# A change to a kernel

A Trainium2 kernel in raw Bass. Each change is traced through the code before it is run; then its result is given, and at the end why.

## The inputs

From the reference program:

~~~python
D_MODEL = 1024
BATCH = 1
SEQ = 512
DEPTH = 1
DEC_BATCH = 8
DEC_SEQ = 4
PAST_LEN = 4096
PAGE_SIZE = 128
N_META = 16
D_CONV = D_MODEL // 2
CONV_W = 31
N_HEADS = 8
HEAD_DIM = 64
D_ATTN = N_HEADS * HEAD_DIM
IDX_HEADS = 8
IDX_DIM = 64
TOP_K_MAX = 256
N_BUCKETS = 32
MAX_EXACT = N_BUCKETS // 2
REL_MAX_DIST = 128
D_FF = 2816
FFN_CONV_W = 3
Q_BLOCK = 64
EPS = 1e-6
ATTN_SCALE = HEAD_DIM ** -0.5
IDX_SCALE = (IDX_HEADS * IDX_DIM) ** -0.5
N_IN = 2 * D_CONV + 3 * D_ATTN + IDX_HEADS * IDX_DIM + IDX_DIM + IDX_HEADS + 2 * D_MODEL
kernel_name = 'hybrid_conformer_dsa_convffn_step'
_drawn_inputs = setup_inputs
def setup_inputs(seed: int = 0) -> dict:
    key = jax.random.key(seed)
    ks = jax.random.split(key, 32)
    n_pages = PAST_LEN // PAGE_SIZE
    n_used = DEC_BATCH * n_pages
    n_pool = n_used + n_used // 4
    def nrm(k, shape, s):
        return jax.random.normal(k, shape, jnp.float32) * s
    return {
        'x_prompt': nrm(ks[0], (BATCH, SEQ, D_MODEL), 1.0),
        'x_sample': nrm(ks[1], (DEC_BATCH, DEC_SEQ, D_MODEL), 1.0),
        'cache_k': nrm(ks[2], (DEPTH, n_pool, PAGE_SIZE, N_HEADS, HEAD_DIM), 1.0),
        'cache_v': nrm(ks[3], (DEPTH, n_pool, PAGE_SIZE, N_HEADS, HEAD_DIM), 1.0),
        'cache_idx_k': nrm(ks[4], (DEPTH, n_pool, PAGE_SIZE, IDX_DIM), 1.0),
        'page_table': jax.random.permutation(ks[5], n_pool)[:n_used].reshape(DEC_BATCH, n_pages).astype(jnp.int32),
        'state_conv': nrm(ks[6], (DEPTH, DEC_BATCH, CONV_W - 1, D_CONV), 0.5),
        'state_ffn_conv': nrm(ks[7], (DEPTH, DEC_BATCH, FFN_CONV_W - 1, D_FF), 1.0),
        'meta_tokens': nrm(ks[8], (N_META, D_MODEL), 1.0),
        'g_attn_norm': 1.0 + nrm(ks[9], (DEPTH, D_MODEL), 0.02),
        'w_in': nrm(ks[10], (DEPTH, D_MODEL, N_IN), D_MODEL ** -0.5),
        'conv_w': nrm(ks[11], (DEPTH, CONV_W, D_CONV), CONV_W ** -0.5),
        'conv_b': nrm(ks[12], (DEPTH, D_CONV), 0.02),
        'conv_ln_g': 1.0 + nrm(ks[13], (DEPTH, D_CONV), 0.02),
        'conv_ln_b': nrm(ks[14], (DEPTH, D_CONV), 0.02),
        'w_a_out': nrm(ks[15], (DEPTH, D_CONV, D_MODEL), D_CONV ** -0.5),
        'q_norm_g': 1.0 + nrm(ks[16], (DEPTH, HEAD_DIM), 0.02),
        'k_norm_g': 1.0 + nrm(ks[17], (DEPTH, HEAD_DIM), 0.02),
        'rel_bias': nrm(ks[18], (N_BUCKETS, N_HEADS), 0.5),
        'w_b_out': nrm(ks[19], (DEPTH, D_ATTN, D_MODEL), D_ATTN ** -0.5),
        'w_o': nrm(ks[20], (DEPTH, D_MODEL, D_MODEL), D_MODEL ** -0.5),
        'g_ffn_norm': 1.0 + nrm(ks[21], (DEPTH, D_MODEL), 0.02),
        'w_up': nrm(ks[22], (DEPTH, D_MODEL, 2 * D_FF), D_MODEL ** -0.5),
        'ffn_conv_w': nrm(ks[23], (DEPTH, FFN_CONV_W, D_FF), FFN_CONV_W ** -0.5),
        'ffn_conv_b': nrm(ks[24], (DEPTH, D_FF), 0.02),
        'w_down': nrm(ks[25], (DEPTH, D_FF, D_MODEL), D_FF ** -0.5),
    }
def setup_inputs(seed=0):
    import zlib
    import numpy as np
    out = dict(_drawn_inputs(seed))
    spreads = {}
    factors = {'conv_b': 4.132,
     'conv_ln_g': 6.946,
     'conv_ln_b': 8.0,
     'q_norm_g': 8.0,
     'k_norm_g': 8.15,
     'g_ffn_norm': 2.707,
     'ffn_conv_b': 5.733,
     'rel_bias': 3.137}
    for name, (base, spread) in spreads.items():
        noise = np.random.default_rng([zlib.crc32(name.encode()), seed]).standard_normal(out[name].shape)
        drawn = base * np.exp(spread * noise) if base else spread * noise
        out[name] = __import__('jax').numpy.asarray(drawn.astype(out[name].dtype))
    for name, factor in factors.items():
        out[name] = (out[name] * factor).astype(out[name].dtype)
    return out
~~~

## The kernel

This version passes the check below. Parts that the changes do not touch are left out, as marked.

~~~python
from contextlib import ExitStack
import numpy as np
import concourse.bass as bass
from concourse import mybir
F32 = mybir.dt.float32
F16 = mybir.dt.float16
I32 = mybir.dt.int32
U32 = mybir.dt.uint32
ALU = mybir.AluOpType
ACT = mybir.ActivationFunctionType
AX = mybir.AxisListType
D_MODEL, SEQ, DEC_BATCH, DEC_SEQ = 1024, 512, 8, 4
PAST_LEN, PAGE_SIZE, N_META = 4096, 128, 16
D_CONV, CONV_W, N_HEADS, HEAD_DIM = 512, 31, 8, 64
IDX_DIM, TOP_K, N_BUCKETS, REL_MAX_DIST = 64, 256, 32, 128
# ... lines 16 to 18 left out
NS = DEC_BATCH * DEC_SEQ
NPR = SEQ + N_META
T = NS + NPR
HALF = T // 2
P = 128
NT = -(-T // P)
ROWS = [min(P, T - P * r) for r in range(NT)]
KM = D_MODEL // P
KC = D_CONV // P
NF = D_FF // P
KEEP_PROMPT = min(TOP_K, NPR // 4)
KEEP_SAMPLE = TOP_K
# ... lines 31 to 33 left out
JT = PAST_LEN // P
# ... lines 35 to 43 left out
COL_A, COL_G, COL_Q, COL_K, COL_V = 0, 512, 1024, 1536, 2048
COL_QI, COL_KW, COL_GA, COL_GB = 2560, 3072, 3144, 4168
KW = IDX_DIM + N_HEADS
# ... lines 47 to 61 left out
def shape_constants():
    pack = np.zeros((P, PACK_W), np.float32)
    part = np.arange(P)
# ... lines 65 to 75 left out
    put("iota16", np.tile(np.arange(16), (P, 1)))
# ... lines 77 to 81 left out
    put("pos", np.tile(np.arange(TOP_K), (P, 1)))
    row, key = np.arange(NS)[:, None], np.arange(NS)[None, :]
# ... lines 84 to 105 left out
class InOrder:
    def __init__(self, engine, own):
        self.engine, self.own, self.count = engine, own, {}
    def __call__(self, instruction, sem=None, free=False):
# ... lines 110 to 116 left out
        self.count[id(sem)] = self.count.get(id(sem), 0) + 1
        if not free:
            self.engine.wait_ge(sem, self.count[id(sem)])
# ... lines 120 to 123 left out
def build_in(nc, IN, OUT, ctx):
# ... lines 125 to 127 left out
        return nc.dram_tensor(name, shape, dt, kind="Internal").ap()
# ... lines 129 to 134 left out
    class Place:
        def __init__(self, at, size):
            self.at, self.end = at, at + size
        def __call__(self, name, shape, dt=F32):
            n = int(np.prod(shape[1:])) * (2 if dt == F16 else 4)
            t = nc.alloc_sbuf_tensor_at(name, shape, dt, offset=self.at)
            self.at += -(-n // 32) * 32
            assert self.at <= self.end, (name, self.at, self.end)
            return t
    fixed = Place(region(16128), 16128)
    XN = region(KM * T * 4)
    WR = region(2 * 16384)
    LONG = region(17920 + 10240 + 11232 + 33600)
    QKT, VN, IDX, ATT = LONG, LONG + 17920, LONG + 28160, LONG + 39392
    M1 = region(KM * T * 4)
    SGB = region(KM * T * 4)
    SEL = region(4 * T * 4)
    SA = region(26700)
# ... lines 153 to 158 left out
    page_i, page_idx, pagef = fixed("page_i", [P, DEC_BATCH], I32), fixed("page_idx", [P, DEC_BATCH], I32), fixed("pagef", [P, DEC_BATCH])
    gather_row = fixed("gather_row", [P, DEC_BATCH, 8], I32)
    bitsS, bitsP = fixed("bitsS", [P, 4], I32), fixed("bitsP", [P, 16], I32)
# ... lines 162 to 167 left out
    def C(name, n=P):
        a, b = PACK[name]
        return pack[0:n, a:b]
# ... lines 171 to 174 left out
    xnT = Place(XN, KM * T * 4)("xnT", [P, KM, T])
# ... lines 176 to 178 left out
    qT, kT = q("qT", [P, KC, T]), q("kT", [P, KC, T])
    vnat = Place(VN, 10240)("vnat", [P, NT, 512])
# ... lines 181 to 188 left out
    q = Place(M1, 2 * KM * T * 4)
    rows_conv, rows_ffn, rows_norm = q("rows_conv", [34, D_CONV]), q("rows_ffn", [4, D_FF]), q("rows_norm", [2, D_MODEL])
    toep_hot, toep_row = q("toep_hot", [N_BUCKETS + 1, TOEP + P - 1]), q("toep_row", [N_HEADS, TOEP + P - 1])
    q = Place(ATT, 33600)
# ... lines 193 to 199 stand in the diff
    hT = q("hT", [P, KC, T])
    sig = q("sig", [P, T])
    stn = q("stn", [120, 2, 512])
    cvo = q("cvo", [120, 512])
    q = Place(ATT, 33600)
    toep = q("toep", [P, N_HEADS, TOEP])
    lg = [q(f"lg{i}", [P, T]) for i in range(2)]
    pr = [q(f"pr{i}", [P, T]) for i in range(2)]
    pT = q("pT", [P, NT, P])
    q = Place(M1, KM * T * 4)
    m1 = q("m1", [P, KM, T])
# ... lines 211 to 221 stand in the diff
    qdup = nc.alloc_sbuf_tensor_at("qdup", [NS, N_HEADS, 2, IDX_DIM], F32, offset=q.at)
    srel = [q(f"srel{i}", [P, T]) for i in range(2)]
    nat = [q(f"nat{i}", [P, 512]) for i in range(2)]
    natsq = q("natsq", [P, 512])
    kinat = q("kinat", [P, NT, IDX_DIM + KW])
    q = Place(SA, 26700)
# ... lines 228 to 262 left out
    offj = st(72, JT)
    thr_need = st(104, 2 * NS)
    scan_base, scan_tot = st(168, NS), st(200, NS)
    cntS, needS, nold = st(232), st(233), st(234)
    cntP, posP, needP = st(236, 4), st(240, 4), st(244, 4)
    mxs, sums, rinv, posS, eqtot = st(248, 2), st(250, 2), st(252, 2), st(254), st(255)
# ... lines 269 to 272 left out
    TB = nc.alloc_psum_tensor("TB", [P, 2, 512], F32)
    UB = nc.alloc_psum_tensor("UB", [P, 2, 512], F32)
    w_in = IN["w_in"][0].rearrange("(k p) n -> p k n", p=P)
    w_up = IN["w_up"][0].rearrange("(k p) n -> p k n", p=P)
    w_dn = IN["w_down"][0].rearrange("(k p) n -> p k n", p=P)
# ... lines 278 to 285 stand in the diff
    w_o = IN["w_o"][0].rearrange("(k p) n -> p k n", p=P)
    blocks += [(f"wo{i}", KM, 512, [(0, 512, w_o[:, :, 512 * i:512 * i + 512])]) for i in range(2)]
    blocks += [(f"up{i}", KM, 512, [(0, 256, w_up[:, :, 256 * i:256 * i + 256]),
# ... lines 289 to 297 stand in the diff
    products += [("dn", n) for n in range(KM)]
    turn = {key: i for i, key in enumerate(products)}
    def block_of(key):
        kind, i = key
        if kind in ("ga", "gb", "wo"):
            return f"{kind}{i // 4}"
        if kind in ("ua", "ub"):
# ... lines 305 to 307 left out
    for key in products:
# ... lines 309 to 318 left out
    names = """cols_ready cols_done toep_ready toep_done toep_scr toep_loaded x_sq x_scaled x_trans xn_done
        qi_nat qk_nat qk_sq nat_trans nat_done t1_ready t1_done kw_nat w_diag q_stored
        ki_page ki_trans ki_done sc_ready sc_done newsc_ready seg_ready seg_done newcol_done
        pi_ready pi_relu pi_acc cnt_ready bis_ready diag_ready bcast_ready rank_ready rank_mm
        hot_ready cmp_ready cmp_free list_ready list_stored list_loaded q_row qb_loaded qk_done hot_free
        sig_done glu_done stn_loaded st_ready st_done cvo_ready cvo_done cvo_stored conv_done ln_sq ln_mm ln_ready silu_done
        g_gate at_logit at_max at_exp at_prob at_trans at_pT at_pv at_o
# ... lines 326 to 332 stand in the diff
    s_ksel = [sem("s_ksel0"), sem("s_ksel1")]
# ... lines 334 to 338 left out
    def tiles(r):
        return P * r, ROWS[r]
    def att_tile(r):
        t0, n = tiles(r)
# ... lines 343 to 352 left out
    def ready(eng, key):
        eng.wait_ge(g_ready, turn[key] + 1)
    def freed(eng, key):
        eng.wait_ge(g_freed[turn[key] % 2], turn[key] // 2 + 1)
    def bank(key):
        return G[turn[key] % 2], (g_freed[turn[key] % 2], turn[key] // 2 + 1)
    X_PIECES = sum(len(x_rows(r)) for r in range(NT))
    CONV_ROWS = [(GLU - EXT, GLU, ())]
    for first in range(0, DEC_BATCH, 3):
        group = range(first, min(first + 3, DEC_BATCH))
# ... lines 363 to 379 stand in the diff
        x = small[:, :].rearrange("p (q v c) -> p q v c", q=4, v=3)
        step(dve.scalar_tensor_tensor(row_list[:, :, :], x[:, :, 0, :], float(PAGE_SIZE), x[:, :, 2, :], ALU.mult, ALU.add), S["list_ready"])
        step(dve.scalar_tensor_tensor(tok_list[:, :, :], x[:, :, 1, :], float(PAGE_SIZE), x[:, :, 2, :], ALU.mult, ALU.add), S["list_ready"])
    def out_rows(eng, prompt, decode, src, done, which):
        for r in which:
# ... lines 385 to 388 left out
            else:
                a = P * r - NS
                eng.dma_start(prompt[a:a + ROWS[r]], x[0:ROWS[r]]).then_inc(done, 16)
    block = ctx.enter_context(nc.Block())
    @block.sync
    def _(sp):
# ... lines 395 to 399 left out
        for dst, src in ((rows_norm[0:1, :], IN["g_attn_norm"]), (rows_norm[1:2, :], IN["g_ffn_norm"]),
# ... lines 401 to 404 left out
            sp.dma_start(dst, src).then_inc(s_rows, 16)
# ... lines 406 to 421 left out
    def _(pe):
# ... lines 423 to 432 left out
        def natural(key, n):
            r = key[1]
            t0, rows = tiles(r)
            out, w = begin(key), weights(key, KM, n)
            pe.wait_ge(S["xn_done"], r + 1)
            for k in range(KM):
                last = pe.matmul(out[0:rows, 0, 0:n], xnT[:, k, t0:t0 + rows], w[:, k, :], start=(k == 0), stop=(k == KM - 1))
            last.then_inc(g_ready, 1)
        def transposed(key, k, n, c, x):
            out, w = begin(key), weights(key, k, n)
            for i, (a, b) in enumerate(halves()):
                for j in range(k):
                    last = pe.matmul(out[:, i, 0:b - a], w[:, j, c:c + P], x[:, j, a:b], start=(j == 0), stop=(j == k - 1))
            last.then_inc(g_ready, 1)
        def transpose_nat(i, r):
            rows = ROWS[r]
            if i >= 1:
                pe.wait_ge(S["nat_done"], i)
            for c in range(KC):
                last = pe.transpose(TB[:, 0, c * P:c * P + rows], nat[i % 2][0:rows, c * P:(c + 1) * P], ident[0:rows, 0:rows])
            last.then_inc(S["nat_trans"], 1)
# ... lines 454 to 462 left out
        pe.wait_ge(S["relpad_done"], 1)
# ... lines 464 to 479 left out
        for r in range(NT):
# ... lines 481 to 484 left out
            if r == 1:
                pe.wait_ge(S["q_dup"], 1)
# ... lines 487 to 495 left out
        for r in range(NT):
            rows = ROWS[r]
            freed(pe, ("kw", r))
            pe.wait_ge(S["t1_done"], r + 1)
            pe.transpose(TB[:, 1, 0:rows], kinat[0:rows, r, 0:2 * IDX_DIM], ident[0:rows, 0:rows]).then_inc(S["t1_ready"], 1)
        pe.wait_ge(S["w_diag"], 1)
        pe.wait_ge(S["t1_done"], NT + 1)
        pe.matmul(TB[:, 1, 0:8 * NS], ones[0:NS, :], junk[0:NS, 0:8 * NS], start=True, stop=True).then_inc(S["t1_ready"], 1)
        pe.wait_ge(S["t1_done"], NT + 2)
# ... lines 505 to 514 left out
        def key_scores(b):
# ... lines 516 to 531 stand in the diff
            last = pe.matmul(TB[0:NS, h % 2, h // 2 * NS:(h // 2 + 1) * NS], qiT[lo:lo + 64, h // 2, 0:NS], kiT[lo:lo + 64, 0:NS], start=True, stop=True)
        last.then_inc(S["newsc_ready"], 1)
        pe.wait_ge(S["sc_done"], 2 * DEC_BATCH)
        for jj in range(8):
            src = scoreT[:, :, :].rearrange("p t j -> p (t j)")[:, jj::JT // SEGS]
            last = pe.transpose(UB[:, jj // 4, (jj % 4) * P:(jj % 4 + 1) * P], src, ident)
        last.then_inc(S["seg_ready"], 1)
        pe.wait_ge(S["newsc_done"], 1)
        pe.matmul(TB[:, 0, 0:NS], C("place", NS), newsc[:, :], start=True, stop=True).then_inc(S["newcol_ready"], 1)
        pe.wait_ge(S["seg_done"], 1)
        pe.wait_ge(S["newcol_done"], 1)
        for i in range(4 * N_HEADS):
            r, h = 1 + i // N_HEADS, i % N_HEADS
            t0, rows, seen, _ = att_tile(r)
            if i >= 2:
                pe.wait_ge(S["pi_relu"], i - 1)
            buf, lo = (TB, UB)[i % 2], 64 * (h % 2)
# ... lines 549 to 555 left out
        def search_sums(key):
            for _ in range(bis_after.get(key, 0)):
                i = searched[0]
                pe.wait_ge(S["cnt_ready"], i + 1)
                pe.matmul(TB[:, 1, 0:1], C("segsum"), cntS, start=True, stop=True).then_inc(S["bis_ready"], 1)
                searched[0] += 1
        for kind, base in (("q", NT), ("k", 2 * NT)):
            for r in range(NT):
                natural((kind, r), 512)
                search_sums((kind, r))
                i = base + r - 1
# ... lines 567 to 596 stand in the diff
        pe.matmul(TB[:, 1, 64:64 + 2 * NS], ones[0:NS, :], diag, start=True, stop=True).then_inc(S["bcast_ready"], 1)
# ... lines 598 to 603 left out
        for i in range(2 * KC):
            if i >= 1:
                pe.wait_ge(S["st_done"], i)
            pe.transpose(TB[:, 0, 0:120], stn[:, i // KC, (i % KC) * P:(i % KC + 1) * P], ident[0:120, 0:120]).then_inc(S["st_ready"], 1)
        pe.wait_ge(S["st_done"], 2 * KC)
        freed(pe, ("a", KC - 1))
        for i, (a, b, _) in enumerate(CONV_ROWS):
            if i >= 1:
                pe.wait_ge(S["cvo_done"], i)
# ... lines 613 to 620 stand in the diff
            pe.wait_ge(S["conv_done"] if stage == 0 else S["ln_sq"], KC)
            for i, (a, b) in enumerate(halves()):
                for c in range(KC):
                    src = hT[:, c, a:b] if stage == 0 else gluT[:, c, a:b]
                    last = pe.matmul(UB[:, i, 0:b - a], ones, src, start=(c == 0), stop=(c == KC - 1))
            last.then_inc(S["ln_mm"], 1)
        pe.wait_ge(S["silu_done"], KC)
        for n in range(KM):
            transposed(("ya", n), KC, D_MODEL, n * P, hT)
        def logits(a):
            r, h = a // N_HEADS, a % N_HEADS
            t0, rows, seen, _ = att_tile(r)
            out, lo = begin(("at", a)), 64 * (h % 2)
# ... lines 634 to 638 left out
        def weighted_sum(a):
            r, h = a // N_HEADS, a % N_HEADS
            t0, rows, _, _ = att_tile(r)
# ... lines 642 to 651 left out
            lo = 64 * (h % 2)
# ... lines 653 to 657 left out
        for h in range(N_HEADS):
            lo = 64 * (h % 2)
# ... lines 660 to 669 left out
        pe.wait_ge(S["newhot_loaded"], 16)
        pe.wait_ge(S["relpad_done"], 2)
        for g in range(2):
# ... lines 673 to 692 left out
            pe.matmul(UB[:, 0, 304:336], C("spread", NS)[:, rows], newneg[:, :], start=True, stop=True).then_inc(S["grp_lt"], 1)
# ... lines 694 to 720 left out
        for n in range(KM):
            out, w = begin(("wo", n)), weights(("wo", n), KM, 512)
            for i, (a, b) in enumerate(halves()):
                for k in range(KM):
                    last = pe.matmul(out[:, i, 0:b - a], w[:, k, (n % 4) * P:(n % 4 + 1) * P], m1[:, k, a:b], start=(k == 0), stop=(k == KM - 1))
                    for r in range(NT if k == 0 else 0):
                        t0, rows = tiles(r)
# ... lines 728 to 751 left out
        def out_trans(n):
# ... lines 753 to 755 left out
            for r in range(NT):
                t0, rows = tiles(r)
# ... lines 758 to 765 left out
    def _(dve):
        step = InOrder(dve, S["dv_own"])
# ... lines 768 to 780 left out
        step(dve.tensor_copy(relpad[:, 120:128], relb[0:N_BUCKETS, :]), S["relpad_done"])
# ... lines 782 to 788 left out
        def xn_out(r):
            t0, rows = tiles(r)
# ... lines 791 to 794 left out
        for r in range(NT):
# ... lines 796 to 800 left out
            step(dve.tensor_scalar(xnat[0:rows, r, :], xnat[0:rows, r, :], y, None, ALU.mult), S["x_scaled"])
# ... lines 802 to 807 stand in the diff
            step(dve.tensor_scalar(ws[0:rows, r, :], kinat[0:rows, r, 2 * IDX_DIM:], IDX_SCALE, None, ALU.mult))
        wsq = ws[0:NS, 0, :].unsqueeze(1).unsqueeze(3).to_broadcast([NS, DEC_BATCH, N_HEADS, DEC_SEQ])
        own = C("own", NS).rearrange("p (b h q) -> p b h q", b=DEC_BATCH, h=N_HEADS)
        step(dve.tensor_tensor(junk[0:NS, 0:8 * NS].rearrange("p (b h q) -> p b h q", b=DEC_BATCH, h=N_HEADS), own, wsq, ALU.mult), S["w_diag"])
        for b in range(DEC_BATCH):
# ... lines 813 to 822 stand in the diff
        for a in range(2):
            src = TB[0:NS, a, 0:4 * NS].rearrange("p (h k) -> p h k", k=NS)
            step(dve.scalar_tensor_tensor(j3[:, a::2, :], src, 0.0, ws[0:NS, 0, a::2].unsqueeze(2).to_broadcast([NS, N_HEADS // 2, NS]), ALU.max, ALU.mult))
        step(dve.tensor_reduce(spare[0:NS, 0:NS], j3.rearrange("p h k -> p k h"), AX.X, ALU.add))
        step(dve.tensor_tensor(newsc[:, :], spare[0:NS, 0:NS], C("newmask", NS), ALU.add), S["newsc_done"])
        dve.wait_ge(S["newcol_ready"], 1)
        step(dve.tensor_scalar(segS[:, 1024:], TB[:, 0, 0:NS], C("unplaced"), None, ALU.add), S["newcol_done"])
        dve.wait_ge(S["seg_done"], 1)
        for i in range(4 * N_HEADS):
            r, h = 1 + i // N_HEADS, i % N_HEADS
            _, rows, seen, u0 = att_tile(r)
            acc = sel[0:rows, r - 1, NS:NS + seen]
# ... lines 835 to 884 stand in the diff
            if kind in "qk":
                t0, rows = tiles(r)
                item = s + NT
                src, free = bank(key)
# ... lines 889 to 898 left out
                dst = nat[item % 2][0:rows, :].rearrange("p (h d) -> p h d", d=64)
                step(dve.tensor_tensor(dst, src[0:rows, 0, :].rearrange("p (h d) -> p h d", d=64), y.unsqueeze(2).to_broadcast([rows, 8, 64]), ALU.mult), free)
                gain = g64[0:rows, "qk".index(kind), :].unsqueeze(1).to_broadcast([rows, 8, 64])
                step(dve.tensor_tensor(dst, dst, gain, ALU.mult), S["qk_nat"])
            if kind == "g":
# ... lines 904 to 907 left out
                if r == 0:
                    for c in range(KC):
                        step(dve.memset(gluT[:, c, 0:EXT], 0.0))
                dve.tensor_tensor(decode, a3[:, 0, 0:NS].rearrange("p (b e) -> p b e", b=DEC_BATCH),
                                  sig[:, 0:NS].rearrange("p (b e) -> p b e", b=DEC_BATCH), ALU.mult)
# ... lines 913 to 921 stand in the diff
            at_thr, rank = junk[0:rows, 0:seen], srel[0][0:rows, 0:seen]
            step(dve.tensor_scalar(at_thr, sc, thr, None, ALU.is_equal))
            step(dve.tensor_tensor_scan(rank, at_thr, at_thr, 0.0, ALU.add, ALU.max))
            step(dve.scalar_tensor_tensor(rank, rank, needP[0:rows, r - 1:r], at_thr, ALU.is_le, ALU.mult))
            step(dve.scalar_tensor_tensor(rank, sc, thr, rank, ALU.is_gt, ALU.add))
            step(dve.tensor_scalar(sc, rank, 1.0, BIG, ALU.subtract, ALU.mult), S["prompt_mask"])
        step(dve.tensor_copy(thr_need[:, 0:1], bitsS[:, 0:1].bitcast(F32)))
        step(dve.tensor_copy(thr_need[:, 1:2], needS), S["pair_ready"])
        dve.wait_ge(S["pick_ready"], 1)
# ... lines 931 to 965 left out
        tbi, tci, tai = (x[:, :].bitcast(I32) for x in (tb, tc, ta))
# ... lines 967 to 986 stand in the diff
        for c in range(KC):
# ... lines 988 to 990 left out
            for k in range(CONV_W):
                a, b = gluT[:, c, k:k + NPR], ext[:, :, k:k + DEC_SEQ]
                if k == 0:
                    dve.tensor_scalar(hT[:, c, NS:], a, w[:, 0:1], w[:, 31:32], ALU.mult, ALU.add).then_inc(S["x_var"], 1)
                    step(dve.tensor_scalar(dec, b, w[:, 0:1], w[:, 31:32], ALU.mult, ALU.add))
                else:
                    dve.wait_ge(S["x_var"], CONV_W * c + k)
                    dve.scalar_tensor_tensor(hT[:, c, NS:], a, w[:, k:k + 1], hT[:, c, NS:], ALU.mult, ALU.add).then_inc(S["x_var"], 1)
# ... lines 999 to 1016 left out
        def at_max(a):
            r, h = a // N_HEADS, a % N_HEADS
            _, rows, seen, u0 = att_tile(r)
# ... lines 1020 to 1027 left out
        def at_prob(a):
            r = a // N_HEADS
            _, rows, seen, _ = att_tile(r)
            dve.wait_ge(S["at_exp"], a + 1)
            one = rinv[0:rows, a % 2:a % 2 + 1]
# ... lines 1033 to 1035 left out
        def key_product(i):
            g, b, qq = i // 16, i // 4, i % 4
# ... lines 1038 to 1068 left out
            step(dve.tensor_scalar(negs[:, 0:TOP_K], C("pos"), nolds, -BIG, ALU.is_ge, ALU.mult))
# ... lines 1070 to 1122 left out
    def _(act):
        step = InOrder(act, S["act_own"])
# ... lines 1125 to 1132 left out
        def take_nat(i, dst, r):
            t0, rows = tiles(r)
            act.wait_ge(S["nat_trans"], i + 1)
            src = TB[:, 0, :].rearrange("p (c t) -> p c t", t=P)[:, :, 0:rows]
            step(act.activation(dst[:, :, t0:t0 + rows], src, ACT.Copy), S["nat_done"], free=True)
        for r in range(NT):
# ... lines 1139 to 1144 left out
            if r == 0:
                freed(act, ("qi", 0))
                twice = nat[0][0:NS, :].rearrange("p (h d) -> p h d", d=IDX_DIM).unsqueeze(2).to_broadcast([NS, N_HEADS, 2, IDX_DIM])
                step(act.activation(qdup[:, :, :, :], twice, ACT.Copy), S["q_dup"], free=True)
            if r >= 1:
# ... lines 1150 to 1157 stand in the diff
            ready(act, ("kw", r))
            act.activation(kinat[0:rows, r, 0:IDX_DIM], src[0:rows, 0, 0:IDX_DIM], ACT.Copy)
            step(act.activation(kinat[0:rows, r, IDX_DIM:], src[0:rows, 0, 0:KW], ACT.Copy), free, free=True)
            if r == 0:
                take_nat(NT - 1, qiT, NT - 1)
        for r in range(NT):
            t0, rows = tiles(r)
            act.wait_ge(S["t1_ready"], r + 2)
# ... lines 1166 to 1177 stand in the diff
            r = 1 + i // N_HEADS
            _, rows, seen, _ = att_tile(r)
            act.wait_ge(S["pi_ready"], i + 1)
            if i >= 2:
                act.wait_ge(S["pi_acc"], i - 1)
            flat = (TB, UB)[i % 2][0:rows, :, :].rearrange("p a b -> p (a b)")[:, 0:seen]
# ... lines 1184 to 1190 stand in the diff
                if s >= 1:
                    act.wait_ge(S["kin_done"], s)
# ... lines 1193 to 1208 stand in the diff
            ext = gluT[:, c, GLU:].rearrange("p (b e) -> p b e", b=DEC_BATCH)[:, 4 * half:4 * half + 4, 0:EXT]
            step(act.activation(ext, TB[:, 0, 0:120].rearrange("p (b e) -> p b e", b=4), ACT.Copy), S["st_done"], free=True)
        stored = 0
        for i, (a, b, batches) in enumerate(CONV_ROWS):
# ... lines 1213 to 1215 left out
            step(act.activation(cvo[0:b - a, :], TB[0:b - a, 0, :], ACT.Copy), S["cvo_done"])
            if not batches:
                act.dma_start(OUT["p_conv"][0, 0], cvo[0:EXT, :]).then_inc(S["cvo_stored"], 16)
                stored += 1
            for m, batch in enumerate(batches):
# ... lines 1221 to 1232 stand in the diff
            act.wait_ge(S["ln_ready"], c + 1)
            step(act.activation(gluT[:, c, 0:T], hT[:, c, :], ACT.Square), S["ln_sq"], free=True)
        for c in range(KC):
            act.wait_ge(S["ln_ready"], KC + c + 1)
# ... lines 1237 to 1246 left out
        def at_exp(a):
            r = a // N_HEADS
            _, rows, seen, _ = att_tile(r)
# ... lines 1250 to 1252 left out
            step(act.activation(pr[a % 2][0:rows, NS:NS + seen], lg[a % 2][0:rows, 0:seen], ACT.Exp, bias=mxs[0:rows, a % 2:a % 2 + 1],
                                accum_out=sums[0:rows, a % 2:a % 2 + 1]), S["at_exp"], free=True)
        at_exp(0)
        for a in range(NT * N_HEADS):
            r, h = a // N_HEADS, a % N_HEADS
            t0, rows, _, _ = att_tile(r)
# ... lines 1259 to 1269 left out
            lo = 64 * (h % 2)
# ... lines 1271 to 1323 left out
    def _(pool):
# ... lines 1325 to 1329 left out
        pool.wait_ge(S["pages_done"], 1)
# ... lines 1331 to 1339 left out
        pool.wait_ge(S["sc_done"], 2 * DEC_BATCH)
        pool.dma_start(stn[:, :, :], IN["state_conv"][0].rearrange("(g b) e c -> (b e) g c", g=2)).then_inc(S["stn_loaded"], 16)
        pool.wait_ge(S["qk_nat"], 1)
# ... lines 1343 to 1345 left out
        for r in range(NT):
            pool.wait_ge(S["qk_nat"], NT + r + 1)
# ... lines 1348 to 1357 left out
        def gather(cache, dst, arrived, i):
            for c in range(2):
                pool.indirect_dma_start(dst[:, c, :], None, cache, bass.IndirectOffsetOnAxis(ap=gather_row[:, i // 4, (i % 4) * 2 + c:(i % 4) * 2 + c + 1].bitcast(U32), axis=0)).then_inc(arrived, 16)
        def keys(b):
# ... lines 1362 to 1375 left out
        pool.wait_ge(S["prompt_mask"], NT - 1)
# ... lines 1377 to 1392 left out
        pool.dma_start(newhot[:, :], IN["c_new"]).then_inc(S["newhot_loaded"], 16)
# ... lines 1394 to 1405 left out
        for r in range(1, NT):
            a = P * r - NS - N_META
            pool.dma_start(OUT["y_prompt"][0, a:a + ROWS[r]], ynat[0:ROWS[r], r, :]).then_inc(s_out, 16)
# ... lines 1409 to 1436 left out
~~~

## The check

Each version is built for the chip and then run in the instruction-level simulator with its race detector on. The run must end, and the outputs must be finite and agree with the reference within bounds. A version can fail by a data race, a semaphore race, a deadlock, NaN or inf, wrong values, a read of memory that it has not written, or a refusal by the build. The simulator fills memory that was never written with NaN and refuses most reads of bytes that still belong to an earlier tile.

## Change 1, to the kernel above

~~~diff
--- before.py
+++ after.py
@@ -193,7 +193,7 @@
     kraw = q("kraw", [P, JT * IDX_DIM])
     kselT = [q(f"kselT{i}", [P, JT // 2, P]) for i in range(2)]
     prod = q("prod", [P, JT, NS])
-    qis = q("qis", [P, DEC_BATCH, N_HEADS, DEC_SEQ])
+    qis = q("qis", [P, DEC_BATCH, 2, NS])
     wB = q("wB", [P, DEC_BATCH, N_HEADS * DEC_SEQ])
     q = Place(ATT, 33600)
     gluT = q("gluT", [P, KC, GLU_T])
@@ -211,11 +211,16 @@
     sgb = Place(SGB, KM * T * 4)("sgb", [P, KM, T])
     x2T = Place(SGB, KM * T * 4)("x2T", [P, KM, T])
     q = Place(M1, 2 * KM * T * 4)
-    hot_a = q("hot_a", [P, P, 16], F16)
-    hot_b = q("hot_b", [P, P, 48], F16)
+    q = Place(SGB, KM * T * 4)
     scoreT = q("scoreT", [P, NS, JT])
     ta, tb, tc = q("ta", [P, NS * JT]), q("tb", [P, NS * JT]), q("tc", [P, NS * JT])
     sel = Place(SEL, 4 * T * 4)("sel", [P, 4, T])
+    HOT = P // 2
+    q = Place(IDX, 11232)
+    hot_a, hot_b = [q("hot_a0", [P, HOT, 16], F16)], [q("hot_b0", [P, HOT, 48], F16)]
+    q = Place(SA, 26700)
+    hot_a.append(q("hot_a1", [P, HOT, 16], F16))
+    hot_b.append(q("hot_b1", [P, HOT, 48], F16))
     q = Place(SA, 26700)
     segS = q("segS", [P, 1024 + NS])
     junk = q("junk", [P, 1024 + NS])
@@ -278,8 +283,8 @@
     def ring(i, k, n):
         return wring[i % 2][:, 0:k * n].rearrange("p (k n) -> p k n", n=n)
     blocks = [(name, KM, n, [(0, n, w_in[:, :, c:c + n])]) for name, c, n in
-              (("qi", COL_QI, 512), ("kw", COL_KW, KW), ("q", COL_Q, 512), ("k", COL_K, 512), ("v", COL_V, 512),
-               ("a", COL_A, 512), ("g", COL_G, 512), ("ga0", COL_GA, 512), ("ga1", COL_GA + 512, 512),
+              (("qi", COL_QI, 512), ("kw", COL_KW, KW), ("v", COL_V, 512), ("ga0", COL_GA, 512), ("q", COL_Q, 512), ("k", COL_K, 512),
+               ("a", COL_A, 512), ("g", COL_G, 512), ("ga1", COL_GA + 512, 512),
                ("gb0", COL_GB, 512), ("gb1", COL_GB + 512, 512))]
     blocks.append(("ya", KC, D_MODEL, [(0, D_MODEL, IN["w_a_out"][0].rearrange("(k p) n -> p k n", p=P))]))
     blocks.append(("yb", KC, D_MODEL, [(0, D_MODEL, IN["w_b_out"][0].rearrange("(k p) n -> p k n", p=P))]))
@@ -289,9 +294,11 @@
                                     (256, 512, w_up[:, :, D_FF + 256 * i:D_FF + 256 * i + 256])]) for i in range(NF // 2)]
     blocks += [(f"dn{i}", NF, P, [(0, P, w_dn[:, :, P * i:P * i + P])]) for i in range(KM)]
     block_at = {b[0]: i for i, b in enumerate(blocks)}
-    products = [(k, r) for k in ("qi", "kw", "q", "k", "v") for r in range(NT)]
+    products = [(k, r) for k in ("qi", "kw") for r in range(NT)]
+    DURING_PAGES = [("v", r) for r in range(NT)] + [("ga", n) for n in range(4)]
+    products += DURING_PAGES + [(k, r) for k in ("q", "k") for r in range(NT)]
     products += [(k, c) for c in range(KC) for k in ("a", "g")]
-    products += [(k, n) for k in ("ga", "gb", "ya") for n in range(KM)]
+    products += [("ga", n) for n in range(4, KM)] + [(k, n) for k in ("gb", "ya") for n in range(KM)]
     products += [("at", a) for a in range(NT * N_HEADS)]
     products += [(k, n) for k in ("yb", "wo") for n in range(KM)]
     products += [(k, f) for f in range(NF) for k in ("ua", "ub")]
@@ -326,7 +333,7 @@
         new_lg new_done hotk_ready hotk_used tok_loaded grp_lt grp_scaled grp_max grp_exp grp_prob grp_pt grp_ptd pv_used ov_ready ov_done
         yb_done wo_done x2_sq x2_mm xn2_done fst_ready fst_done fst_loaded ua_in ua_conv ua_silu ua_h
         xres_loaded y_chunk y_trans y_nat tail_in tail_trans tail_done dv_own act_own pe_own pool_own kin_done v_nat v_stored
-        q_dup newsc_done newcol_ready pair_ready pick_ready pages_done relpad_done toep_clear prompt_mask newhot_loaded sel_free x_var""".split()
+        q_dup newsc_done newcol_ready pair_ready pick_ready pages_done relpad_done toep_clear prompt_mask newhot_loaded sel_free x_var qis_clear""".split()
     S = {n: sem(n) for n in names}
     k_stored = [sem("k_stored0"), sem("k_stored1")]
     s_kraw = sem("s_kraw")
@@ -363,17 +370,17 @@
         CONV_ROWS.append((GLU + first * (EXT + DEC_SEQ), GLU + (group[-1] + 1) * (EXT + DEC_SEQ), group))
     GROUP = DEC_BATCH // 2
     COMPARE = 32
-    SLOTS = [("q", r) for r in range(NT)] + [("k", r) for r in range(NT)] + [("v", r) for r in range(NT)]
-    SLOTS += [(k, c) for c in range(KC) for k in ("a", "g")]
+    SLOTS = [("q", r) for r in range(NT)] + [("k", r) for r in range(NT)]
+    SLOTS += [(k, c) for c in range(KC) for k in ("a", "g")] + [("ga", n) for n in range(4, KM)]
     bis_after = {}
     left = COMPARE + 1
     for key in SLOTS:
-        n = min(2 if key[0] in "qkv" else 1, left)
+        n = min(1 if key[0] in "qk" else 2, left)
         bis_after[key] = n
         left -= n
     assert left == 0
     def take_list(dve, step, b):
-        dve.wait_ge(S["cmp_ready"], b + 1)
+        dve.wait_ge(S["cmp_ready"], 2 * b + 2)
         if b >= 1:
             dve.wait_ge(S["list_stored"], 32 * b)
         step(dve.tensor_copy(small[:, :], TB[0:16, 1, 256:448]), S["cmp_free"])
@@ -516,16 +523,21 @@
             pe.wait_ge(S["ki_done"], 2 * b + 2)
             if b >= 1:
                 pe.wait_ge(S["sc_done"], 2 * b - 1)
-            for j in range(JT):
-                lo = 64 * (j % 2)
-                last = pe.matmul(UB[:, j % 2, (j // 2) * NS:(j // 2 + 1) * NS], kselT[b % 2][lo:lo + 64, j // 2, :],
-                                 qis[lo:lo + 64, b].rearrange("p h q -> p (h q)"), start=True, stop=True)
+            for i in range(JT // 2):
+                last = pe.matmul(UB[:, i // 8, (i % 8) * 2 * NS:(i % 8 + 1) * 2 * NS], kselT[b % 2][:, i, :],
+                                 qis[:, b].rearrange("p a x -> p (a x)"), start=True, stop=True)
             last.then_inc(S["sc_ready"], 1)
         key_pages(0)
         for b in range(DEC_BATCH):
+            key, n = DURING_PAGES[b]
+            if key == "v":
+                natural((key, n), 512)
+            else:
+                transposed((key, n), KM, 512, (n % 4) * P, xnT)
+            key_scores(b)
             if b + 1 < DEC_BATCH:
                 key_pages(b + 1)
-            key_scores(b)
+        transposed(("ga", 3), KM, 512, 3 * P, xnT)
         pe.wait_ge(S["ki_done"], 2 * DEC_BATCH)
         for h in range(N_HEADS):
             lo = 64 * (h % 2)
@@ -567,30 +579,34 @@
                 if i >= NT:
                     pe.wait_ge(S["qk_nat"], i - NT + 1)
                     transpose_nat(i, i % NT)
-        for r in range(NT):
-            natural(("v", r), 512)
-            search_sums(("v", r))
-            if r == 0:
-                pe.wait_ge(S["qk_nat"], 2 * NT)
-                transpose_nat(3 * NT - 1, NT - 1)
         def ranks(first):
             pe.wait_ge(S["rank_ready"], 1 + (not first))
             pe.matmul(TB[:, 1, 128:128 + NS], C("tri"), scan_tot, start=True, stop=True)
             pe.matmul(TB[0:NS, 1, 192:193], scan_tot, ones[:, 0:1], start=True, stop=True).then_inc(S["rank_mm"], 1)
         def compaction(b):
-            pe.wait_ge(S["hot_ready"], b + 1)
             if b >= 1:
                 pe.wait_ge(S["cmp_free"], b)
             for qq in range(DEC_SEQ):
+                i = qq // 2
+                if qq % 2 == 0:
+                    pe.wait_ge(S["hot_ready"], 2 * b + i + 1)
                 for j in range(JT):
-                    last = pe.matmul(TB[0:16, 1, 256 + qq * 48:256 + (qq + 1) * 48], hot_a[:, qq * JT + j, :], hot_b[:, qq * JT + j, :],
+                    x = (qq % 2) * JT + j
+                    last = pe.matmul(TB[0:16, 1, 256 + qq * 48:256 + (qq + 1) * 48], hot_a[i][:, x, :], hot_b[i][:, x, :],
                                      start=(j == 0), stop=(j == JT - 1))
-            last.then_inc(S["cmp_ready"], 1)
+                if qq % 2:
+                    last.then_inc(S["cmp_ready"], 1)
         for c in range(KC):
             transposed(("a", c), KM, 512, c * P, xnT)
             search_sums(("a", c))
             transposed(("g", c), KM, 512, c * P, xnT)
             search_sums(("g", c))
+            if c == 0:
+                pe.wait_ge(S["qk_nat"], 2 * NT)
+                transpose_nat(3 * NT - 1, NT - 1)
+        for n in range(4, KM):
+            transposed(("ga", n), KM, 512, (n % 4) * P, xnT)
+            search_sums(("ga", n))
         pe.wait_ge(S["pair_ready"], 1)
         pe.matmul(TB[0:NS, 1, 32:34], C("pick"), thr_need[:, 0:2], start=True, stop=True).then_inc(S["pick_ready"], 1)
         pe.wait_ge(S["diag_ready"], 1)
@@ -613,8 +629,6 @@
             for c in range(KC):
                 last = pe.transpose(TB[0:b - a, 0, c * P:(c + 1) * P], gluT[:, c, a:b], ident)
             last.then_inc(S["cvo_ready"], 1)
-        for n in range(KM):
-            transposed(("ga", n), KM, 512, (n % 4) * P, xnT)
         for n in range(KM):
             transposed(("gb", n), KM, 512, (n % 4) * P, xnT)
         for stage in range(2):
@@ -802,6 +816,7 @@
             if r >= 1:
                 xn_out(r - 1)
         xn_out(NT - 1)
+        step(dve.memset(qis[:, :, :, :], 0.0), S["qis_clear"])
         for r in range(NT):
             rows = ROWS[r]
             freed(dve, ("kw", r))
@@ -813,10 +828,8 @@
             dve.wait_ge(S["sc_ready"], b + 1)
             if b == 0:
                 dve.wait_ge(S["t1_done"], NT + 2)
-            for a in range(2):
-                src = UB[:, a, :].rearrange("p (j x) -> p j x", x=NS)
-                step(dve.scalar_tensor_tensor(prod[:, a::2, :], src, 0.0, wB[:, b, :].unsqueeze(1).to_broadcast([P, JT // 2, NS]), ALU.max, ALU.mult),
-                     S["sc_done"] if a else None)
+            src = UB[:, :, :].rearrange("p a (j x) -> p (a j) x", x=NS)
+            step(dve.scalar_tensor_tensor(prod[:, :, :], src, 0.0, wB[:, b, :].unsqueeze(1).to_broadcast([P, JT, NS]), ALU.max, ALU.mult), S["sc_done"])
             step(dve.tensor_reduce(scoreT[:, 4 * b:4 * b + 4, :], prod[:, :, :].rearrange("p j (h q) -> p q j h", q=DEC_SEQ), AX.X, ALU.add), S["sc_done"])
         dve.wait_ge(S["newsc_ready"], 1)
         j3 = junk[0:NS, 0:8 * NS].rearrange("p (h k) -> p h k", h=N_HEADS)
@@ -835,50 +848,41 @@
             dve.wait_ge(S["pi_relu"], i + 1)
             before = C("neg")[0:rows, u0:u0 + seen] if h == 0 else acc
             step(dve.scalar_tensor_tensor(acc, srel[i % 2][0:rows, 0:seen], ws[0:rows, r, h:h + 1], before, ALU.mult, ALU.add), S["pi_acc"])
-        decode_steps, prompt_steps = [0], [0]
-        def decode_step():
-            i = decode_steps[0]
-            decode_steps[0] += 1
+        steps = [0]
+        def search_step():
+            i = steps[0]
+            steps[0] += 1
             thr, op = 0.0, ALU.is_ge
             if 1 <= i < COMPARE:
-                step(dve.tensor_scalar(bitsS[:, 1:2], bitsS[:, 0:1], 1 << (31 - i), None, ALU.bitwise_or))
+                step(dve.tensor_scalar(bitsS[:, 1:2], bitsS[:, 0:1], 1 << (31 - i), None, ALU.bitwise_or), free=True)
+                step(dve.tensor_scalar(bitsP[:, 4:8], bitsP[:, 0:4], 1 << (31 - i), None, ALU.bitwise_or))
                 thr = bitsS[:, 1:2].bitcast(F32)
             elif i == COMPARE:
-                step(dve.tensor_tensor(bitsS[:, 0:1], bitsS[:, 0:1], bitsS[:, 3:4], ALU.add))
+                step(dve.tensor_tensor(bitsS[:, 0:1], bitsS[:, 0:1], bitsS[:, 3:4], ALU.add), free=True)
+                step(dve.tensor_tensor(bitsP[:, 0:4], bitsP[:, 0:4], bitsP[:, 12:16], ALU.add))
                 thr, op = bitsS[:, 0:1].bitcast(F32), ALU.is_gt
-            step(dve.tensor_scalar(junk[:, :], segS[:, :], thr, None, op, ALU.add, accum_out=cntS), S["cnt_ready"])
-            dve.wait_ge(S["bis_ready"], i + 1)
-            total = TB[:, 1, 0:1]
-            if i == 0:
-                step(dve.tensor_scalar(posS, total, float(KEEP_SAMPLE), None, ALU.is_ge))
-                step(dve.tensor_scalar(bitsS[:, 3:4], total, float(KEEP_SAMPLE), None, ALU.is_lt))
-                step(dve.tensor_scalar(bitsS[:, 0:1], bitsS[:, 3:4], 31, None, ALU.logical_shift_left))
-            elif i < COMPARE:
-                step(dve.tensor_scalar(bitsS[:, 2:3], total, float(KEEP_SAMPLE), posS, ALU.is_ge, ALU.is_equal))
-                step(dve.scalar_tensor_tensor(bitsS[:, 0:1], bitsS[:, 2:3], 31 - i, bitsS[:, 0:1], ALU.logical_shift_left, ALU.bitwise_or))
-            else:
-                step(dve.tensor_scalar(needS, total, -1.0, float(KEEP_SAMPLE), ALU.mult, ALU.add))
-        def prompt_step():
-            i = prompt_steps[0]
-            prompt_steps[0] += 1
-            if 1 <= i < COMPARE:
-                step(dve.tensor_scalar(bitsP[:, 4:8], bitsP[:, 0:4], 1 << (31 - i), None, ALU.bitwise_or))
-            elif i == COMPARE:
-                step(dve.tensor_tensor(bitsP[:, 0:4], bitsP[:, 0:4], bitsP[:, 12:16], ALU.add))
+            step(dve.tensor_scalar(junk[:, :], segS[:, :], thr, None, op, ALU.add, accum_out=cntS), S["cnt_ready"], free=True)
             for r in range(1, NT):
                 _, rows, seen, _ = att_tile(r)
                 at = r - 1 if i == COMPARE else r + 3
                 thr = 0.0 if i == 0 else bitsP[0:rows, at:at + 1].bitcast(F32)
-                step(dve.tensor_scalar(junk[0:rows, 0:seen], sel[0:rows, r - 1, NS:NS + seen], thr, None,
-                                       ALU.is_gt if i == COMPARE else ALU.is_ge, ALU.add, accum_out=cntP[0:rows, r - 1:r]))
+                step(dve.tensor_scalar(srel[0][0:rows, 0:seen], sel[0:rows, r - 1, NS:NS + seen], thr, None,
+                                       op, ALU.add, accum_out=cntP[0:rows, r - 1:r]), free=r < NT - 1)
+            dve.wait_ge(S["bis_ready"], i + 1)
+            total = TB[:, 1, 0:1]
             if i == 0:
-                step(dve.tensor_scalar(posP, cntP, float(KEEP_PROMPT), None, ALU.is_ge))
-                step(dve.tensor_scalar(bitsP[:, 12:16], cntP, float(KEEP_PROMPT), None, ALU.is_lt))
-                step(dve.tensor_scalar(bitsP[:, 0:4], bitsP[:, 12:16], 31, None, ALU.logical_shift_left))
+                for bits, pos, count, keep, a, b in ((bitsS, posS, total, KEEP_SAMPLE, 0, 1), (bitsP, posP, cntP, KEEP_PROMPT, 0, 4)):
+                    neg = bits[:, 3 * b:4 * b]
+                    step(dve.tensor_scalar(pos, count, float(keep), None, ALU.is_ge), free=True)
+                    step(dve.tensor_scalar(neg, count, float(keep), None, ALU.is_lt))
+                    step(dve.tensor_scalar(bits[:, 0:b], neg, 31, None, ALU.logical_shift_left))
             elif i < COMPARE:
+                step(dve.tensor_scalar(bitsS[:, 2:3], total, float(KEEP_SAMPLE), posS, ALU.is_ge, ALU.is_equal), free=True)
                 step(dve.scalar_tensor_tensor(bitsP[:, 8:12], cntP, float(KEEP_PROMPT), posP, ALU.is_ge, ALU.is_equal))
+                step(dve.scalar_tensor_tensor(bitsS[:, 0:1], bitsS[:, 2:3], 31 - i, bitsS[:, 0:1], ALU.logical_shift_left, ALU.bitwise_or), free=True)
                 step(dve.scalar_tensor_tensor(bitsP[:, 0:4], bitsP[:, 8:12], 31 - i, bitsP[:, 0:4], ALU.logical_shift_left, ALU.bitwise_or))
             else:
+                step(dve.tensor_scalar(needS, total, -1.0, float(KEEP_SAMPLE), ALU.mult, ALU.add), free=True)
                 step(dve.tensor_scalar(needP, cntP, -1.0, float(KEEP_PROMPT), ALU.mult, ALU.add))
         for s, key in enumerate(SLOTS):
             kind, r = key
@@ -913,9 +917,7 @@
                 dve.tensor_tensor(gluT[:, r, EXT:EXT + HALF - NS], a3[:, 0, NS:], sig[:, NS:HALF], ALU.mult)
                 step(dve.tensor_tensor(gluT[:, r, EXT + HALF - NS:GLU], a3[:, 1, :], sig[:, HALF:], ALU.mult), free)
             for _ in range(bis_after[key]):
-                decode_step()
-            for _ in range(2 if s < 10 else 1):
-                prompt_step()
+                search_step()
         for r in range(1, NT):
             _, rows, seen, _ = att_tile(r)
             sc, thr = sel[0:rows, r - 1, NS:NS + seen], bitsP[0:rows, r - 1:r].bitcast(F32)
@@ -967,20 +969,21 @@
         step(dve.tensor_scalar(tbi, tc[:, :], 1.0, None, ALU.subtract))
         step(dve.tensor_scalar(tai, tbi, 4, None, ALU.arith_shift_right))
         step(dve.tensor_scalar(tci, tbi, 15, None, ALU.bitwise_and))
-        for b in range(DEC_BATCH):
-            if b >= 1:
-                dve.wait_ge(S["cmp_ready"], b)
-            part = slice(4 * b * JT, 4 * (b + 1) * JT)
-            iota = C("iota16").unsqueeze(1).to_broadcast([P, P, 16])
-            step(dve.tensor_tensor(hot_a[:, :, :], tai[:, part].unsqueeze(2).to_broadcast([P, P, 16]), iota, ALU.is_equal))
-            step(dve.tensor_tensor(hot_b[:, :, 0:16], tci[:, part].unsqueeze(2).to_broadcast([P, P, 16]), iota, ALU.is_equal))
-            row = offj.unsqueeze(1).to_broadcast([P, 4, JT]).unsqueeze(3).to_broadcast([P, 4, JT, 16])
-            b4 = hot_b[:, :, :].rearrange("p (q j) c -> p q j c", q=4)
-            for qq in range(4):
-                step(dve.tensor_tensor(b4[:, qq, :, 32:48], b4[:, qq, :, 0:16], offj.unsqueeze(2).to_broadcast([P, JT, 16]), ALU.mult))
-            step(dve.tensor_scalar(hot_b[:, :, 16:32], hot_b[:, :, 0:16], C("page_of"), None, ALU.mult))
-            step(dve.tensor_scalar(hot_b[:, :, 0:16], hot_b[:, :, 0:16], pagef[:, b:b + 1], None, ALU.mult), S["hot_ready"])
-            if b >= 1:
+        iota = C("iota16").unsqueeze(1).to_broadcast([P, HOT, 16])
+        for x in range(2 * DEC_BATCH):
+            b, i = x // 2, x % 2
+            if x >= 2:
+                dve.wait_ge(S["cmp_ready"], x - 1)
+            part = slice(x * HOT, (x + 1) * HOT)
+            one, other = hot_a[i], hot_b[i]
+            step(dve.tensor_tensor(one[:, :, :], tai[:, part].unsqueeze(2).to_broadcast([P, HOT, 16]), iota, ALU.is_equal), free=True)
+            step(dve.tensor_tensor(other[:, :, 0:16], tci[:, part].unsqueeze(2).to_broadcast([P, HOT, 16]), iota, ALU.is_equal))
+            for qq in range(2):
+                keys = slice(qq * JT, (qq + 1) * JT)
+                step(dve.tensor_tensor(other[:, keys, 32:48], other[:, keys, 0:16], offj.unsqueeze(2).to_broadcast([P, JT, 16]), ALU.mult), free=True)
+            step(dve.tensor_scalar(other[:, :, 16:32], other[:, :, 0:16], C("page_of"), None, ALU.mult))
+            step(dve.tensor_scalar(other[:, :, 0:16], other[:, :, 0:16], pagef[:, b:b + 1], None, ALU.mult), S["hot_ready"])
+            if x >= 2 and i == 1:
                 take_list(dve, step, b - 1)
         take_list(dve, step, DEC_BATCH - 1)
         dve.wait_ge(S["st_done"], 2 * KC)
@@ -1150,8 +1153,12 @@
                 take_nat(r - 1, qiT, r - 1)
             if r == 1:
                 act.wait_ge(S["t1_ready"], 1)
-                step(act.activation(qis[:, :, :, :].rearrange("p b h q -> p h b q"),
-                                    TB[:, 1, 0:8 * NS].rearrange("p (h b q) -> p h b q", h=N_HEADS, b=DEC_BATCH), ACT.Copy), S["t1_done"], free=True)
+                act.wait_ge(S["qis_clear"], 1)
+                for a in range(2):
+                    half = slice(64 * a, 64 * a + 64)
+                    last = act.activation(qis[half, :, a, :].rearrange("p b (h q) -> p h b q", h=N_HEADS),
+                                          TB[half, 1, 0:8 * NS].rearrange("p (h b q) -> p h b q", h=N_HEADS, b=DEC_BATCH), ACT.Copy)
+                step(last, S["t1_done"], free=True)
         for r in range(NT):
             rows = ROWS[r]
             src, free = bank(("kw", r))
@@ -1166,12 +1173,26 @@
             step(act.activation(kiT[:, t0:t0 + rows], TB[:, 1, 0:rows], ACT.Copy), S["t1_done"], free=True)
         act.wait_ge(S["t1_ready"], NT + 2)
         step(act.activation(wB[:, :, :].rearrange("p b x -> p (b x)"), TB[:, 1, 0:8 * NS], ACT.Copy), S["t1_done"], free=True)
+        def gate(kind, n):
+            src, free = bank((kind, n))
+            ready(act, (kind, n))
+            dst = m1 if kind == "ga" else sgb
+            step(act.activation(dst[:, n, :].rearrange("p (i t) -> p i t", i=2), src[:, :, 0:HALF], ACT.Sigmoid), free, free=True)
+        def during_pages(kind, n):
+            if kind == "v":
+                src, free = bank((kind, n))
+                ready(act, (kind, n))
+                step(act.activation(vnat[0:ROWS[n], n, :], src[0:ROWS[n], 0, :], ACT.Copy), free, free=True)
+            else:
+                gate(kind, n)
         for b in range(DEC_BATCH):
             for hh in range(2):
                 act.wait_ge(S["ki_trans"], 2 * b + hh + 1)
                 if b >= 2 and hh == 0:
                     act.wait_ge(S["sc_ready"], b - 1)
                 step(act.activation(kselT[b % 2][:, 8 * hh:8 * hh + 8, :], TB[:, :, :].rearrange("p a (i k) -> p (a i) k", k=P), ACT.Copy), S["ki_done"], free=True)
+            during_pages(*DURING_PAGES[b])
+        during_pages(*DURING_PAGES[-1])
         act.wait_ge(S["seg_ready"], 1)
         step(act.activation(segS[:, 0:1024], UB[:, :, :].rearrange("p a b -> p (a b)"), ACT.Copy), S["seg_done"], free=True)
         for i in range(4 * N_HEADS):
@@ -1184,7 +1205,7 @@
             step(act.activation(srel[i % 2][0:rows, 0:seen], flat, ACT.Relu), S["pi_relu"], free=True)
         for s, key in enumerate(SLOTS):
             kind, r = key
-            t0, rows = tiles(r)
+            rows = ROWS[r] if kind in "qk" else P
             src, free = bank(key)
             if kind in "qk":
                 ready(act, key)
@@ -1193,16 +1214,15 @@
                 step(act.activation(natsq[0:rows, :], src[0:rows, 0, :], ACT.Square), S["qk_sq"], free=True)
                 if s >= 1:
                     take_nat(NT + s - 1, qT if s - 1 < NT else kT, (s - 1) % NT)
-            if kind == "v":
-                ready(act, key)
-                step(act.activation(vnat[0:rows, r, :], src[0:rows, 0, :], ACT.Copy), free, free=True)
-                if r == 0:
-                    take_nat(3 * NT - 1, kT, NT - 1)
+            if kind == "ga":
+                gate(kind, r)
             if kind == "g":
                 ready(act, key)
                 if r >= 1:
                     freed(act, ("a", r - 1))
                 step(act.activation(sig[:, :].rearrange("p (i t) -> p i t", i=2), src[:, :, 0:HALF], ACT.Sigmoid), free, free=True)
+                if r == 0:
+                    take_nat(3 * NT - 1, kT, NT - 1)
         for i in range(2 * KC):
             half, c = i // KC, i % KC
             act.wait_ge(S["st_ready"], i + 1)
@@ -1221,12 +1241,9 @@
                 p0 = m * (EXT + DEC_SEQ) + DEC_SEQ
                 act.dma_start(OUT["s_conv"][0, batch], cvo[p0:p0 + EXT, :]).then_inc(S["cvo_stored"], 16)
                 stored += 1
-        act.wait_ge(S["cmp_ready"], DEC_BATCH)
-        for kind, dst in (("ga", m1), ("gb", sgb)):
-            for n in range(KM):
-                src, free = bank((kind, n))
-                ready(act, (kind, n))
-                step(act.activation(dst[:, n, :].rearrange("p (i t) -> p i t", i=2), src[:, :, 0:HALF], ACT.Sigmoid), free, free=True)
+        act.wait_ge(S["cmp_ready"], 2 * DEC_BATCH)
+        for n in range(KM):
+            gate("gb", n)
         act.wait_ge(S["conv_done"], KC)
         act.wait_ge(S["cvo_ready"], len(CONV_ROWS))
         for c in range(KC):
~~~

### Trace

1. Hunks in order.
 - `qis` becomes `[P, 8, 2, 32]`, 2048 B per partition instead of 1024.
 - `scoreT/ta/tb/tc` start at SGB. `hot_a`, `hot_b` become two half-size pairs, at IDX and at SA.
 - `blocks` and `products` are reordered, `DURING_PAGES` is new, and `SLOTS` loses its v entries and gains ga4..7; semaphore `qis_clear` is new.
 - `take_list` waits for `2 * b + 2`.
 - PE: paired key scores into UB, v and ga0..3 among the pages, split compaction, ga4..7 in the search, last kT transpose moved.
 - DVE: memset of `qis`, one product per batch, merged `search_step`, 16 half one-hot rounds.
 - ACT: two `qis` copies, `gate`, `during_pages`, new slot kinds, `cmp_ready` waited to 16.

2. Sizes. T = 560, HALF = 280, KM*T*4 = 17920. SGB holds 4 x 4096 = 16384, which fits. ATT holds kraw 8192, kselT 16384, prod 4096, qis 2048, wB 1024: 31744 of 33600. Each hot pair is 2048 + 6144 = 8192, against 11232 in IDX and 26700 in SA. The build has space.

3. Paired scores. Pair i writes `UB[:, i // 8, (i % 8) * 64 : ...]`: i=0 gives bank 0, 0:64; i=7 gives 448:512; i=15 gives bank 1, 448:512. No matmul crosses a bank. The lhsT is all 128 partitions of `kselT[..][:, i, :]`, even key slot in the lower half and odd in the upper. `qis[half, :, a, :]` is filled only where half equals a, so column set a receives key slot 2i+a only. DVE flattens `(a j)` to index 2i+a, the index the old `prod[:, a::2]` produced. Does the other half hold NaN? `dve.memset(qis, 0.0)` fills it, ACT waits for `qis_clear`, and PE's waits run through `t1_done`.

4. `sc_done` is still incremented twice per batch. PE waits for `2 * b - 1` before overwriting UB: for b=1 that is 1, the product read; for b=7 it is 13, the product of b=6. The counts hold, and the final wait for 16 is met.

5. Could `qis_clear` block? It follows `xn_out(NT - 1)`, and ACT waits for it in its trip r=1. PE needs ACT's later trips for qi banks and `nat_done`. If the last x transposes lay inside PE's qi loop, a cycle could form. The lines holding them (464 to 484) are left out, so this cannot be settled; it stays a risk.

6. Product order. Turns: qi 0-4, kw 5-9, v 10-14, ga0..3 15-18, q 19-23, k 24-28, a/g 29-36, ga4..7 37-40, gb 41 on. PE issues v0 at b=0, v4 at b=4, ga2 at b=7, then ga3. ACT calls `DURING_PAGES[b]` for b=0..7 and then `[-1]`, the same order. Blocks a and g are numbers 6 and 7, in different ring slots; ga1 is 8. `freed` and `bank` take counts from `turn`, so they follow the reorder.

7. ACT at b=0 copies both kselT halves before v0; PE issues v0 before `key_scores(0)`. The first half of PE's `key_pages(1)` needs the kselT reads of TB, which come before ACT's v0 copy. No loop appears in the printed part.

8. Search. SLOTS: 10 q/k at 1, 8 a/g at 2, 4 ga at 2, with the last cut to 1: 10 + 16 + 7 = 33 = COMPARE + 1, so the assert holds. PE calls `search_sums` after each same key. "ga" is not a substring of "qk", so the branch tests select correctly; ACT's `ROWS[r]` is read only for q/k.

9. Dependencies inside `search_step`. At i=1, `bitsS[:, 1:2]` is written free, then the bitsP write waits for the own count covering both, then both are read. The count into cntS signals `cnt_ready`; PE sums; DVE waits for `bis_ready`. cntP is ordered by the non-free r=4 pass. The 2:3 and 8:12 results are covered by the second instruction's wait, and the two shift-or updates by the last one's. At i=0, pos and neg are awaited before the shift finishes; at i=32, needS is covered by needP. All reads of `total` precede the next `cnt_ready`, so PE cannot overwrite one early.

10. The prompt counts r=1..3 write `srel[0]` free, one over the other. Is that a race? These values are never read, and the Trainium skill's VectorE page has the next op not starting until the pipe empties; its warning there concerns read after write, not this. Whether the race detector complains about write after write is not shown. cntP columns are distinct. A moderate doubt remains.

11. Moved kT transpose. PE passes `search_sums(("g", 0))`, waits for `qk_nat` 10, then transposes index 14. ACT frees the g bank before `take_nat(14)`. DVE's two search steps in g0 need only PE's sums, issued before the transpose. No cycle. The transpose writes TB bank 0; the sums live in bank 1.

12. Compaction. Round x waits for `cmp_ready >= x - 1`: x=2 waits for 1, the release of buffer 0 by b=0's first half; x=15 waits for 14, the release of x=13. PE waits for `hot_ready` 2b+1 and 2b+2 and increments after qq=1 and qq=3. `take_list(b-1)` runs at x=2b+1 with wait 2b; PE's b needs `cmp_free` b and gets it there. The last list waits for 16. Index `(qq % 2) * JT + j` matches `part = x * 64`. Free writes in a round are disjoint, and the in-place scaling of 0:16 comes after an awaited op that covers the earlier readers.

13. Aliases. hot_*0 lies over IDX, whose definitions are left out; if it holds qiT/kiT, their prompt reads end before DVE's last `pi_relu`. hot_*1 covers SA 0..8192, which is segS and junk (8448 B). After the search DVE reads these itself, but a second `Place(SA, 26700)` has left-out contents. Gathers there that start after batch 0's list would meet `hot_b1` writes. The lines are absent.

14. m1 in M1 now comes early. rows_conv 2048 + rows_ffn 11264 + rows_norm 4096 = 17408 B are loaded at the start; their PE uses would precede the product that ACT waits for, though those lines are left out. Nothing printed in the hot or score tiles remains in M1. toep_row can overlap the new scoreT place; the wait after its store is among left-out lines. ta..tc under sgb are protected by ACT's `cmp_ready` 16 before `gate("gb", n)`, since every one-hot read precedes it.

15. Weighing. Every printed count, shape and order closes. The riskiest new access is the one-hot reuse in SA, for which `dve.wait_ge(S["cmp_ready"], x - 1)` orders the pair itself. The remaining doubts are unprinted tenants of SA and toep_row (a data race), the free writes of `srel[0]`, and the `qis_clear` order. No definite fault follows from the printed lines, so a pass is forecast, with a data race the next most likely result.

Verdict before the run: it passes the check (chance of passing: 62 in 100).

### Result

The version failed with a data race.

~~~text
RaceCondition: Single-core race (core 0)
WRITE(srel0_118) without proper synchronization with prior op WRITE(srel0_118) which is DVE instruction #157, but this WRITE is only synchronized with DVE instructions through #155.
Prior Instruction I-5789 : DVE TensorScalarPtr out=[dt.float32@srel0_118_set:[[560, 128], [1, 224]], dt.float32@stat_52_set+236:[[300, 128], [1, 1]]] in=[dt.float32@sel_110_set+32:[[2240, 128], [1, 224]], 0] op0=AluOpType.is_ge reverse0=False op1=AluOpType.add reverse1=False apply_transpose=False is_tensor_scalar_addr=False is_scalar_tensor_tensor=False is_tensor_tensor_scan=False negate_second_output=False  update:S[dv_own]++1
Current Instruction I-5790 : DVE TensorScalarPtr out=[dt.float32@srel0_118_set:[[560, 128], [1, 352]], dt.float32@stat_52_set+237:[[300, 128], [1, 1]]] in=[dt.float32@sel_110_set+592:[[2240, 128], [1, 352]], 0] op0=AluOpType.is_ge reverse0=False op1=AluOpType.add reverse1=False apply_transpose=False is_tensor_scalar_addr=False is_scalar_tensor_tensor=False is_tensor_tensor_scan=False negate_second_output=False  update:S[dv_own]++1
~~~

## Trying a fix

Step 10 found this fault: I-5789 (r=1, 224 columns) and I-5790 (r=2, 352) both write `srel0_118` from column 0, while the wait covers #155, not prior #157. Each pass must be awaited; the other printed free writes go to disjoint bytes.

~~~diff
--- before.py
+++ after.py
@@ -868,5 +868,5 @@
                 thr = 0.0 if i == 0 else bitsP[0:rows, at:at + 1].bitcast(F32)
                 step(dve.tensor_scalar(srel[0][0:rows, 0:seen], sel[0:rows, r - 1, NS:NS + seen], thr, None,
-                                       op, ALU.add, accum_out=cntP[0:rows, r - 1:r]), free=r < NT - 1)
+                                       op, ALU.add, accum_out=cntP[0:rows, r - 1:r]))
             dve.wait_ge(S["bis_ready"], i + 1)
             total = TB[:, 1, 0:1]
~~~

Each pass over `srel[0]` is now followed by a wait on its own count, so the next write comes after it. No semaphore total or space changes, and PE's sum still starts from `cnt_ready` before these passes. The race hid everything after the first search step; chiefly `hot_a1` and `hot_b1` in SA may meet the left-out second tenants of that region while gathers run. That keeps the chance moderate. Chance of passing: 66 in 100.

The patched version passed the check.

The run confirms that awaiting every count closes the race; none of the tenants of SA at which the forecast guessed from left-out lines raised a fault there (not run on a chip). The patch cures it, giving up the overlap of the r = 1 to 3 passes that `free` allowed. "Each pass must be awaited" is too strong: separate scratch columns for each r at the destination would also do. That the other free writes go to disjoint bytes is too broad as well: `junk` is rewritten free at each step, and one of the waits that order those writes is the wait for `bis_ready`, which follows the earlier count's `cnt_ready`.

## Why change 1 failed

The deciding rule comes from the message: two overlapping writes by the Vector engine need a wait or an explicit drain between them. Before the change these counts wrote `junk` through a plain `step`, whose wait protected them. On a chip the code indicates no harm (not run): nobody reads these comparison results, the `cntP` columns are distinct and awaited, and `rank` rewrites `srel[0]` only after later waits.

The trace in hindsight. Step 10 raised the pair but left it as a moderate doubt: "These values are never read", plus "the next op not starting until the pipe empties". The first point shows the values harmless, but the check fails any race. The second took issue order for completion: the Trainium skill's VectorE page calls that gap no data-visibility fence and adds that an op which is not held starts earlier.

The printed code pointed to the need. `InOrder` waits for the count of the semaphore that its instruction raises unless `free`, and the conv loop waits on `x_var` before it reads and rewrites `hT`. Step 10 also left out r = 4, which is issued over r = 3's free write before its own wait.

Step 15 then wrote "Every printed count, shape and order closes" and "No definite fault follows from the printed lines", both false, and ranked this certain overlap among mere doubts. Its other doubts, the SA and `toep_row` tenants and the `qis_clear` order, stand in the patched version too, which passes.

To carry over. When an edit drops same-engine waits, compare the output ranges of each free instruction, elementwise scratch outputs beside `accum_out` included, with what every later instruction touches, and its input ranges with what every later instruction writes, until a wait or an explicit drain covers the free one. On the Vector engine, an overlap of two writes with no wait or explicit drain between them fails the race check even if nobody reads the bytes.
